# A change to a kernel

A Trainium2 kernel in Tile. Each change is traced through the code before it is run; then its result is given, and at the end why.

## The inputs

From the reference program:

~~~python
D_MODEL = 1024
BATCH = 1
SEQ = 512
DEPTH = 1
N_META = 16
HEAD_DIM = 64
N_Q_HEADS = D_MODEL // HEAD_DIM
N_KV_HEADS = N_Q_HEADS // 4
Q_PER_KV = N_Q_HEADS // N_KV_HEADS
WINDOW = 128
BLOCK = 128
ATTN_WIDTH = N_Q_HEADS * HEAD_DIM
KV_WIDTH = N_KV_HEADS * HEAD_DIM
SSM_GROUP = 16
SSM_WIDTH = D_MODEL // 2
SSM_GROUPS = SSM_WIDTH // SSM_GROUP
SSM_STATE = 64
D_FF = ((8 * D_MODEL // 3 + 255) // 256) * 256
NORM_EPS = 1e-6
NEG_INF = -1e30
SPLITS = [ATTN_WIDTH, ATTN_WIDTH + KV_WIDTH, ATTN_WIDTH + 2 * KV_WIDTH,
          ATTN_WIDTH + 2 * KV_WIDTH + SSM_WIDTH,
          ATTN_WIDTH + 2 * KV_WIDTH + SSM_WIDTH + D_MODEL]
IN_WIDTH = SPLITS[-1] + D_MODEL
DEPTH_2 = 2
CHUNK = 64
Q_BLOCK = 128
PLE_DIM = 256
MLA_HEADS = 16
MLA_Q_LORA = D_MODEL // 2
MLA_KV_LORA = D_MODEL // 4
MLA_NOPE = 128
MLA_ROPE = 64
MLA_V = 128
ROPE_THETA = 10000.0
GLA_HEADS = 4
GLA_QK = D_MODEL // 2
GLA_VD = D_MODEL
GLA_DK = GLA_QK // GLA_HEADS
GLA_DV = GLA_VD // GLA_HEADS
def setup_inputs(seed=0):
    out = dict(first_inputs(seed))
    for name, value in second_inputs(seed + 1).items():
        if name != "x":
            out[name + "_2"] = value
    return out
def setup_inputs(seed=0):
    import zlib
    import numpy as np
    out = dict(_drawn_inputs(seed))
    spreads = {}
    factors = {'ffn1_norm': 7.078,
     'mix_norm': 8.0,
     'attn_sinks': 8.0,
     'ssm_a_re': 64.0,
     'ssm_a_im': 3.994,
     'ssm_log_step': 4.087,
     'ssm_b_re': 5.618,
     'ssm_b_im': 5.635,
     'ssm_c_re': 5.594,
     'ssm_c_im': 5.57,
     'ffn2_norm': 8.0,
     'final_norm': 3.138,
     'mla_q_norm_2': 8.0,
     'mla_kv_norm_2': 8.0,
     'mla_w_uq_2': 3.306,
     'mla_w_uk_2': 3.645,
     'gla_b_a_2': 6.144,
     'gla_o_norm_2': 40.145,
     'ln1_g_2': 4.588,
     'ln1_b_2': 4.424,
     'ln2_g_2': 4.331,
     'ln2_b_2': 4.477,
     'ffn_conv_b_2': 8.0,
     'ple_b_gate_2': 64.0}
    for name, (base, spread) in spreads.items():
        noise = np.random.default_rng([zlib.crc32(name.encode()), seed]).standard_normal(out[name].shape)
        drawn = base * np.exp(spread * noise) if base else spread * noise
        out[name] = __import__('jax').numpy.asarray(drawn.astype(out[name].dtype))
    for name, factor in factors.items():
        out[name] = (out[name] * factor).astype(out[name].dtype)
    return out
~~~

## The kernel

This version passes the check below. Parts that the changes do not touch are left out, as marked.

~~~python
# ... lines 1 to 4 stand in the diff
import concourse.bass as bass
import concourse.tile as tile
from concourse import bass_utils, mybir
F32 = mybir.dt.float32
F32R = mybir.dt.float32r
I32 = mybir.dt.int32
AF = mybir.ActivationFunctionType
ALU = mybir.AluOpType
AX = mybir.AxisListType
PSUM = bass.MemoryType.PSUM
DRAM = bass.MemoryType.DRAM
P = 128
D = 1024
KD = D // P
S = 512
NM = 16
T1 = S + NM
# ... lines 22 to 27 stand in the diff
        self.n = 0
    def add(self, name, n):
        self.col[name] = self.n
        self.n += n
VEC = Vecs()
for _n, _c in (("ffn1_norm", 8), ("mix_norm", 8), ("ffn2_norm", 8), ("final_norm", 8),
               ("mla_q_norm", 4), ("mla_kv_norm", 2), ("ln1_g", 16), ("ln1_b", 16), ("ln2_g", 16), ("ln2_b", 16),
# ... lines 35 to 38 left out
def build(nc, tc, A, out):
    with ExitStack() as es:
        body(nc, tc, A, out, es)
def body(nc, tc, A, out, es):
    cp = es.enter_context(tc.tile_pool(name="cp", bufs=1))
    wp = es.enter_context(tc.tile_pool(name="wp", bufs=2))
    sm = es.enter_context(tc.tile_pool(name="sm", bufs=2))
    zp = es.enter_context(tc.tile_pool(name="zp", bufs=1))
    psp = {}
    dr = es.enter_context(tc.tile_pool(name="dr", bufs=1, space=DRAM))
    V, SC, GP, PE = nc.vector, nc.scalar, nc.gpsimd, nc.tensor
    def tt(o, a, b, op, e=None):
        return (e or V).tensor_tensor(o, a, b, op=op)
    def mul(o, a, b, e=None):
        return tt(o, a, b, ALU.mult, e)
    def add(o, a, b, e=None):
        return tt(o, a, b, ALU.add, e)
    def sub(o, a, b, e=None):
        return tt(o, a, b, ALU.subtract, e)
    def ts(o, a, s1, s2=None, op0=ALU.mult, op1=ALU.add, e=None):
        if s2 is None:
            return (e or V).tensor_scalar(o, a, s1, None, op0=op0)
        return (e or V).tensor_scalar(o, a, s1, s2, op0=op0, op1=op1)
    def stt(o, a, s, b, op0, op1):
        return V.scalar_tensor_tensor(o, a, s, b, op0=op0, op1=op1)
    def act(o, a, f, **kw):
        return SC.activation(o, a, f, **kw)
    def chain(op, prev):
        if prev is None:
            return op()
        with tc.issue_after(prev.ins):
            return op()
    def psm():
        return psp["pool"].tile([P, 2, 512], F32, tag="mm", name="mm", bufs=3)
    def pss(tag="b"):
        tag = tag if tag in psp["tags"] else "b" if "b" in psp["tags"] else "s"
        return psp["pool"].tile([P, 512], F32, tag=tag, name="ps_" + tag, bufs=psp["tags"][tag])
    def banks(**tags):
        if psp:
            psp["cm"].__exit__(None, None, None)
        psp["cm"] = tc.tile_pool(name=f"ps{len(woff)}", bufs=1, space=PSUM)
        psp["pool"] = psp["cm"].__enter__()
        psp["tags"] = tags
# ... lines 82 to 102 stand in the diff
        raw = wp.tile([P, 1024], F32, tag="raw", name="raw", bufs=2)
        nc.sync.dma_start(raw[:, :n], A[name][off:off + P * n].rearrange("(p n) -> p n", p=P))
        hi = wp.tile([P, 1024], F32R, tag="whi", name="whi", bufs=5)
        lo = wp.tile([P, 1024], F32R, tag="wlo", name="wlo", bufs=5)
        chain(lambda: act(hi[:, :n], raw[:, :n], AF.Copy), hold.get("act"))
        chain(lambda: sub(lo[:, :n], raw[:, :n], hi[:, :n].bitcast(F32)), hold.get("dve"))
        ready.setdefault(name, []).append((hi, lo))
    def wload(name, n):
        if not ready.get(name):
            fetch(name, n)
        return ready[name].pop(0)
    C528 = ((0, 264), (264, 528))
    C512 = ((16, 528),)
    CS = ((0, 512),)
    def mm3(o, w, c, m0, x, cols, m=P):
        kt = len(x)
        for k in range(kt):
            a = k * c + m0
# ... lines 121 to 128 stand in the diff
        return o[:m]
    def nat(ws, c, m0, n, x, t0, m):
        o = pss()
        kt = len(x)
        kw_ = kt // len(ws)
# ... lines 134 to 141 stand in the diff
    def rsqrt(v, shape, scale, eps):
        x = sm.tile([P, 8], F32, name="rs_x")[:, :shape]
        y = sm.tile([P, 8], F32, name="rs_y")[:, :shape]
        t = sm.tile([P, 8], F32, name="rs_t")[:, :shape]
        u = sm.tile([P, 8], F32, name="rs_u")[:, :shape]
        if scale is None:
            x = v
        else:
            ts(x, v, scale, eps)
        ts(y.bitcast(I32), x.bitcast(I32), -0.5, float(0x5F3759DF))
        mul(t, y, y)
        mul(t, t, x)
        ts(u, t, 0.375, -1.25)
        mul(u, u, t)
        stt(y, u, 1.875, y, ALU.add, ALU.mult)
        mul(t, y, y)
        mul(t, t, x)
        ts(u, t, -0.5, 1.5)
        mul(y, y, u)
        return y
    def split_scaled(src, g, k, n):
        zh = zp.tile([P, n], F32R, name=f"zh{k}")
        zl = zp.tile([P, n], F32R, name=f"zl{k}")
        act(zh, src, AF.Copy, scale=g)
        stt(zl, src, g, zh.bitcast(F32), ALU.mult, ALU.subtract)
        return zh, zl
    def sumsq(tiles):
        acc = zp.tile([P, T1], F32, name="acc")
        n = tiles[0].shape[1]
        for k, t in enumerate(tiles):
            if k == 0:
                act(acc[:, :n], t, AF.Square)
            else:
                sq = zp.tile([P, T1], F32, name="sq", bufs=2)
                act(sq[:, :n], t, AF.Square)
                add(acc[:, :n], acc[:, :n], sq[:, :n], None if k == len(tiles) - 1 else GP)
        return acc[:, :n]
# ... lines 179 to 208 stand in the diff
        w = n // na
        v = lambda t: t.rearrange("p (a n) -> p a n", a=na)
        mc = tuple((c0 - cols[0][0], c1 - cols[0][0]) for c0, c1 in cols)
        def down(mids):
            seg = len(mids)
            nt = 8 // seg
            for c in range(8 // nt):
                w2 = wload(w2n, 1024)
                for mo in range(nt):
                    k = c * nt + mo
                    p2 = proj(w2, nt * P, mo * P, mids, mc)[:, :na, :w]
                    stt(v(hs[k]), p2, 0.5, v(hs[k]), ALU.mult, ALU.add)
        pend = None
        for si, seg in enumerate(SEGS):
            mids = []
            for _ in range(seg):
                p1 = proj(wload(w1n, 1024), P, 0, z, cols)[:, :na, :w]
# ... lines 226 to 235 left out
                last = sub(ml, b, mh.bitcast(F32))
# ... lines 237 to 256 left out
    def sincos(pool, x, sh, tag):
        hp = math.pi / 2
        c1 = 1.5703125
# ... lines 260 to 263 left out
        ts(k, k, MAGIC, op0=ALU.subtract)
# ... lines 265 to 273 left out
        ts(cs, cs, 1.0, op0=ALU.add)
        ts(u, k, 0.25, MAGIC)
        ts(u, u, MAGIC, op0=ALU.subtract)
# ... lines 277 to 296 left out
        ts(k, k, MAGIC, op0=ALU.subtract)
# ... lines 298 to 302 left out
        ts(o, o, 1.0, op0=ALU.add)
        ts(k, k, 127.0, op0=ALU.add)
        V.tensor_copy(ki, k)
        ts(ki, ki, 23, op0=ALU.logical_shift_left)
        mul(o, o, ki.bitcast(F32))
        return o
    def cmul(orr, oi, ar, ai, br, bi, t0, t1, e=None):
# ... lines 310 to 315 left out
    def ssm_params(sp):
# ... lines 317 to 324 left out
        t0 = sp.tile(sh, F32, name="st0")
# ... lines 326 to 364 left out
        va = lambda t: t[:, :512].rearrange("p (a c) -> p a c", c=32)
# ... lines 366 to 377 left out
        for hf in range(2):
# ... lines 379 to 423 left out
            for q in range(2):
                bst = sp.tile([P, 4, 2, P], F32, name="bst")
                for hh in range(2):
                    pt = pss()
# ... lines 428 to 444 left out
    def ssm_quarter(q, sp):
# ... lines 446 to 451 left out
        M = sp.tile([P, 4, P], F32, name="M")
# ... lines 453 to 469 left out
        t0, t1, t2, t3 = (sp.tile(sh, F32, name=f"sq{i}") for i in range(4))
        for hf in range(2):
            pb = [pss(), pss()]
# ... lines 473 to 484 left out
        V.tensor_tensor_scan(fl(t1), fl(rho), fl(t0), 0.0, op0=ALU.mult, op1=ALU.add)
        V.tensor_tensor_scan(fl(t3), fl(rho), fl(t2), 0.0, op0=ALU.mult, op1=ALU.add)
# ... lines 487 to 491 left out
        add(t2, t2, t3, GP)
        py = pss()
        for a in range(4):
            o = py[:, a * P:(a + 1) * P]
            PE.matmul(o, M[:, a], U[:, a, 4:], start=True, stop=False)
            PE.matmul(o, G[:, 0, a * P:(a + 1) * P], t0[:, a, 3:131], start=False, stop=False)
            PE.matmul(o, G[:, 1, a * P:(a + 1) * P], t2[:, a, 3:131], start=False, stop=True)
        y0 = sp.tile([P, 512], F32, name="y0", tag="sq1")
        y1 = sp.tile([P, 512], F32, name="y1", tag="sq3")
        act(y0, py, AF.Square)
        ts(y0, y0, 0.044715, 1.0)
        mul(y0, y0, py)
        act(y0, y0, AF.Tanh, scale=math.sqrt(2 / math.pi))
        stt(y1, y0, 1.0, py, ALU.add, ALU.mult)
        yd = y_d[q * P:(q + 1) * P].rearrange("(a e c) (j m) -> e j c a m", a=4, e=2, j=4)
        for e in range(2):
            for j in range(4):
# ... lines 509 to 514 stand in the diff
        swiglu(ph, z, R, C528, T1, "ffn1_w1", "ffn1_w3", "ffn1_w2", h, lambda: next(par, None))
        fetch("w_in", 1024)
    def dump(tiles, n):
        od = out.rearrange("(k p t) -> k p t", p=P, t=n)
        for k, t in enumerate(tiles):
            nc.sync.dma_start(od[k], t)
    z, r, R = rms_operand(h, "mix_norm", 1.0 / D, 1e-6)
    hr = [t[:, NM:] for t in h]
    Rr = R[:, NM:]
    mask = cp.tile([P, 272 + 144], F32, name="mask")
    nc.sync.dma_start(mask, A["mask"])
    sink = cp.tile([P, 16], F32, name="sink")
    nc.sync.dma_start(sink, A["sinks"])
    with tc.tile_pool(name="m1", bufs=1) as mp:
        att = mp.tile([P, 8, S], F32, name="att")
        with tc.tile_pool(name="m2", bufs=1) as ap_:
# ... lines 531 to 553 left out
            for j in range(5):
                c0, m = (0, NM) if j == 0 else (NM + (j - 1) * P, P)
# ... lines 556 to 581 left out
            def scores1(u):
                pp, n = u
                W = 144 if n == 0 else 272
# ... lines 585 to 587 left out
                sc = [ap_.tile([P, 4, 272], F32, name="sc", bufs=3) for _ in range(2)]
                st = [[sm.tile([P, 4], F32, name=f"at{j}{s_}", bufs=2) for j in range(3)] for s_ in range(2)]
                for i in range(4):
                    pq = [pss("q"), pss("q")]
# ... lines 592 to 614 left out
            def turn1(u):
                pp, n = u
                W = 144 if n == 0 else 272
                sc, mt = live.pop(u)
# ... lines 619 to 624 left out
                for s_ in range(2):
                    pT = ap_.tile([P, 2, 512], F32, name="pT", bufs=2)
                    for j in range(1 if n == 0 else 0, 2):
                        pt = pss("t")
                        c0 = W - P if j else NM
# ... lines 630 to 637 left out
            def values1(u):
                pp, n = u
# ... lines 640 to 657 left out
                    gate(zp.tile([P, T1], F32, name="acc" if ui == 5 else "sq", bufs=1 if ui == 5 else 2)[:, :S])
# ... lines 659 to 664 left out
        with tc.tile_pool(name="m3", bufs=2) as gp_:
# ... lines 666 to 677 left out
            for i in range(8):
# ... lines 679 to 681 left out
                stt(ga, ga, 1.0, att[:, i], ALU.add, ALU.mult)
                wg = wload("glu", 1024)
                qa = proj(wg, 256, 0, yo, CS)
                qb = proj(wg, 256, P, yo, CS)
                gb = gp_.tile([P, S], F32, name="gb")
                act(gb, qb[:, 0], AF.Tanh, scale=0.5)
                stt(gb, gb, 1.0, qa[:, 0], ALU.add, ALU.mult)
                stt(gs, gs, 1.0, gb, ALU.add, ALU.mult)
                stt(ga, gs, 0.5, ga, ALU.mult, ALU.add)
                gh = gp_.tile([P, S], F32R, name=f"gh{i}", bufs=1)
                gl = gp_.tile([P, S], F32R, name=f"gl{i}", bufs=1)
                act(gh, ga, AF.Copy)
                sub(gl, ga, gh.bitcast(F32))
                mg.append((gh, gl))
            for k in range(8):
                p = proj(wload("w_out", 1024), P, 0, mg, CS)
# ... lines 698 to 703 stand in the diff
    sinT = rp.tile([P, S], F32, name="sinT")
    mmask = rp.tile([P, 4, S], F32, name="mmask")
    def rope_tables(tp):
        yield
        pi = tp.tile([P, S + 4], I32, name="pi")
        nc.sync.dma_start(pi, A["pos"])
        pf = tp.tile([P, S], F32, name="pf")
        V.tensor_copy(pf, pi[:, :S])
        ts(pf, pf, vcol("inv_freq", 0))
        sn, cs = sincos(tp, pf, [P, S], "rt")
        V.tensor_copy(cosT, cs)
        ts(sinT, sn, vcol("rope_sign", 0))
        ts(pi, pi, 6, op0=ALU.arith_shift_right)
        pc = tp.tile([P, S + 4], F32, name="pc")
        V.tensor_copy(pc, pi)
        for b in range(4):
            ts(mmask[:, b], pc[:, :S], pc[:, S + b:S + b + 1], NEG, ALU.is_gt, ALU.mult)
    z, _, R = rms_operand(hr, "ffn2_norm", 1.0 / D, 1e-6)
    with tc.tile_pool(name="rt", bufs=1) as tp, tc.tile_pool(name="f2", bufs=2) as ph:
        rope = rope_tables(tp)
        swiglu(ph, z, R, CS, S, "ffn2_w1", "ffn2_w3", "ffn2_w2", hr, lambda: next(rope, None))
    fetch("mla_in", 1024)
    fetch("mla_in", 1024)
# ... lines 727 to 736 stand in the diff
            self.aq = zp.tile([P, T1], F32, name="acc")[:, :S]
            self.ad = pool.tile([P, S], F32, name="ad", bufs=1)
        def put(self, k, m):
            x = self.xs[k]
            if k == 0:
                stt(x, x, self.a, m, ALU.mult, ALU.add)
                pc = pss("s")
# ... lines 744 to 791 stand in the diff
        zl = zp.tile([P, S], F32R, name=f"zl{k}")
        act(zh, x, AF.Copy)
        sub(zl, x, zh.bitcast(F32))
        return zh, zl
    def conv_ffn(li, xs, a, mixer):
        with tc.tile_pool(name=f"cf{li}", bufs=2) as ph:
            pt, pp = [], []
            for k in range(2):
                t = ph.tile([P, S], F32, name="pt", tag="pg")
                nc.sync.dma_start(t, A["pT"].rearrange("(l k p t) -> l k p t", l=2, p=P, t=S)[li, k])
                th = ph.tile([P, S], F32R, name=f"pth{k}", bufs=1)
                tl = ph.tile([P, S], F32R, name=f"ptl{k}", bufs=1)
# ... lines 804 to 822 stand in the diff
            z = close(norm, "ln1", "w_up")
            norm = Norm(ph, xs, 1.0)
            def up(j):
                ts_ = []
                for half in range(2):
                    c = li * 132 + half * NF + j
                    p = proj(wload("w_up", 1024), P, 0, z, CS)[:, 0]
                    t = ph.tile([P, S], F32, name=f"cv{half}")
                    act(t, p, AF.Identity, scale=vcol("conv_w", c + 88), bias=vcol("conv_b", li * 44 + half * NF + j))
                    stt(t[:, 1:], p[:, :S - 1], vcol("conv_w", c + 44), t[:, 1:], ALU.mult, ALU.add)
                    stt(t[:, 2:], p[:, :S - 2], vcol("conv_w", c), t[:, 2:], ALU.mult, ALU.add)
                    ts_.append(t)
                u, g = ts_
                act(g, g, AF.Gelu_apprx_tanh)
                mul(u, u, g, GP if j < NF - 1 else None)
                mh = ph.tile([P, S], F32R, name="mh", bufs=9)
                ml = ph.tile([P, S], F32R, name="ml", bufs=9)
# ... lines 840 to 856 left out
            for si, seg in enumerate(SEGS):
                mids = []
                for _ in range(seg):
                    mids.append(up(j))
# ... lines 861 to 864 left out
                hold.clear()
            down(si, pend)
            hb = sm.tile([P, 8], F32, name="hb")
            ts(hb, vec[:, VEC.col["ple_b"] + li * 8:VEC.col["ple_b"] + li * 8 + 8], 0.5)
            z = close(norm, "ln2", "ple_g")
            for k in range(8):
                p = proj(wload("ple_g", 1024), P, 0, z, CS)[:, 0]
                t = ph.tile([P, S], F32, name="pg")
                act(t, p, AF.Tanh, scale=0.5, bias=hb[:, k:k + 1])
                stt(t, t, 1.0, pp[k], ALU.add, ALU.mult)
# ... lines 875 to 888 stand in the diff
            mul(o, x, cosT)
            for i in range(4):
                a, b = slice(32 * i, 32 * i + 32), slice(32 * (i ^ 1), 32 * (i ^ 1) + 32)
                mul(t[a], x[b], sinT[b])
            add(o, o, t)
        rotate(k1, k2, kr)
        kh = mp.tile([P, S], F32R, name="kh", bufs=1)
# ... lines 896 to 902 stand in the diff
                tl = mp.tile([P, S], F32R, name=f"{pre}l{k}", bufs=1)
                g = vcol(gname, k)
# ... lines 905 to 924 stand in the diff
                t = mp.tile([P, S], F32, name="qn", bufs=4)
                mul(t, proj(w, 256, e * P, oq, CS)[:, 0], Rq)
                d["q"].append(t)
                yield
            p = proj(wload("w_uq", 512), P, 0, oq, CS)[:, 0]
            qr = mp.tile([P, S], F32, name="qr", bufs=1)
            q2 = mp.tile([P, S], F32, name="q2", bufs=1)
            rotate(qr, q2, p)
            d["r"] = []
            for e in range(2):
                t = mp.tile([P, S], F32R, name=f"qr{e}")
                a, b = slice(64 * e, 64 * e + 64), slice(64 - 64 * e, 128 - 64 * e)
                act(t[a], qr[a], AF.Copy)
# ... lines 938 to 955 stand in the diff
                w = wload("mla_o", 1024)
                for mo in range(2):
                    k = c * 2 + mo
                    p = proj(w, 256, mo * P, [og[gi * 4 + i] for i in range(4)], CS)[:, 0]
                    if put:
                        put(k, p)
                    elif gi == 0:
                        stt(hr[k], hr[k], RT2, p, ALU.mult, ALU.add)
                    else:
                        add(hr[k], hr[k], p)
                    yield
        live = {}
        def scores(u):
# ... lines 969 to 977 left out
            sc = mp.tile([P, S], F32, name="sc", bufs=4)
# ... lines 979 to 985 left out
        def turn(u):
            hd_, b = u
            N = (b + 1) * P
            sc = live[u]
            pt = pss("t")
# ... lines 991 to 995 left out
        def values(u):
            hd_, b = u
            e, vt = hd_ % 2, pair[hd_ // 2]["v"]
            if b == 0:
                live[hd_] = pss("o")
            po, pT = live[hd_], live.pop(u)
            for kt in range(b + 1):
                PE.matmul(po[:, b * P:(b + 1) * P], vt[:, kt, e * P:(e + 1) * P], pT[:, kt * P:(kt + 1) * P],
                          start=(kt == 0), stop=(kt == b))
            if b == 3:
                oh = zp.tile([P, S], F32R, name=f"zh{hd_ % 8}")
                ol = zp.tile([P, S], F32R, name=f"zl{hd_ % 8}")
                act(oh, po, AF.Copy)
                sub(ol, po, oh.bitcast(F32))
                og[hd_] = (oh, ol)
        def take(gens, n):
            while n > 0 and gens:
                try:
                    next(gens[0])
# ... lines 1015 to 1021 stand in the diff
        pq, oq_ = [], []
        for i in range(nu + 2):
            if i < nu:
                if i % 8 == 0 and i // 8 + 1 < 8:
                    take(pq, 99)
                    pq.append(project(i // 8 + 1))
                scores(units[i])
            take(pq, 1)
            if 1 <= i <= nu:
                turn(units[i - 1])
            if i % 8 == 4:
                take(pq, 1)
            if i % 2 == 1:
                take(oq_, 1)
            if i >= 2:
                values(units[i - 2])
                if (i - 1) % 16 == 0 and i < nu:
                    oq_.append(output((i - 2) // 16))
# ... lines 1040 to 1046 stand in the diff
        nc.sync.dma_start(gc[:, :P + 2], A["gla_c"])
        on = mp.tile([P, D], F32, name="on", bufs=1)
        nc.sync.dma_start(on, A["gla_on"])
        wa2 = mp.tile([17, 512], F32, name="wa2", bufs=1)
        nc.sync.dma_start(wa2, A["gla_a2"])
        p = proj(wload("gla_a", 128), 16, 0, z, CS, m=16)[:, 0]
        aT = mp.tile([17, S], F32, name="aT", bufs=1)
        V.memset(aT, 1.0)
        act(aT[:16], p, AF.Copy)
        L = [mp.tile([P, 2, S], F32, name="L", tag="rg", bufs=4) for _ in range(2)]
        lm = [mp.tile([P, 2, S], F32, name="lm", tag="rg", bufs=4) for _ in range(2)]
        half = lambda t, b: t[b // 2][:, b % 2]
        for b in range(4):
            p = pss("s")
            PE.matmul(p, aT[:, b * P:(b + 1) * P], wa2)
            act(half(L, b), p, AF.Abs)
            ts(half(lm, b), p, 0.0, op0=ALU.min)
# ... lines 1064 to 1075 left out
        pd = pss("s")
# ... lines 1077 to 1090 left out
        vt = mp.tile([P, 4, D], F32, name="gv", bufs=1)
# ... lines 1092 to 1105 left out
        def recur(hh):
            hc = slice(hh * P, (hh + 1) * P)
            prev = None
            po[hh] = []
            for b in range(4):
# ... lines 1111 to 1116 left out
                for c in range(2):
                    n = 2 * b + c
                    s_ = mp.tile([P, 256], F32, name="S", bufs=6)
# ... lines 1120 to 1123 left out
                    prev = s_
# ... lines 1125 to 1175 left out
def chunked(w, kt, c):
    K, M = w.shape
    return np.ascontiguousarray(w.reshape(kt, P, M // c, c).transpose(2, 1, 0, 3)).reshape(-1)
# ... lines 1179 to 1184 left out
def arrays(I):
    f = {k: np.asarray(v) for k, v in I.items()}
    arr = {}
# ... lines 1188 to 1212 left out
    prev = np.where(kj > qi, 0, NEG).astype(np.float32)
# ... lines 1214 to 1216 left out
    ga_ = lambda x: x.reshape(16, 2, 64).transpose(1, 2, 0).reshape(P, 16)
    def blk(x):
        o = np.zeros((2, 64, 16, 2, 16), np.float32)
        x = x.reshape(16, 2, 64, 16)
        for e in range(2):
            o[e, :, :, e] = x[:, e].transpose(1, 0, 2)
        return o.reshape(P, 512)
    ls = np.broadcast_to(f["ssm_log_step"][0][:, None], (32, 64))
    arr["ssm"] = np.concatenate([ga_(f["ssm_a_re"][0]), ga_(f["ssm_a_im"][0]), ga_(ls), blk(f["ssm_b_re"][0]), blk(f["ssm_b_im"][0]),
                                 blk(f["ssm_c_re"][0].transpose(0, 2, 1)), blk(f["ssm_c_im"][0].transpose(0, 2, 1))], 1)
    dm = np.zeros((2, 16, 16, 2, 16), np.float32)
    d = f["ssm_d"][0].reshape(16, 2, 16)
    for e in range(2):
        for c in range(16):
            dm[e, c, :, e, c] = d[:, e, c]
    arr["ssm_dm"] = dm.reshape(32, 512)
    pos = f["positions_2"][0]
# ... lines 1234 to 1240 stand in the diff
    arr["w_uq"] = np.concatenate([chunked(t[:, i], 4, t.shape[2]) for i in range(8) for t in (nope, rope)])
    wk, wv = (f["mla_w_%s_2" % n][0].reshape(256, 8, 256) for n in ("uk", "uv"))
    arr["w_ukv"] = chunked(np.concatenate([wk, wv], 2).reshape(256, 4096), 2, 512)
    arr["mla_o"] = segchunk(f["mla_w_o_2"][0], (4, 4, 4, 4))
    w = f["gla_w_in_2"][0]
    kvr = [segchunk(w[:, c:c + 256], (4, 4)) for c in (*range(1024, 2048, 256), *range(512, 1024, 256), *range(2048, 3072, 256))]
    arr["gla_in"] = np.concatenate([chunked(w[:, :512], 8, P)] + kvr)
    arr["gla_a"] = chunked(w[:, 3072:], 8, 16)
    arr["gla_o"] = chunked(f["gla_w_o_2"][0], 8, P)
    arr["gla_a2"] = np.concatenate([f["gla_w_a2_2"][0], f["gla_b_a_2"]], 0)
    arr["gla_on"] = np.broadcast_to(f["gla_o_norm_2"][0], (P, D))
# ... lines 1252 to 1255 left out
    arr["gla_c"] = np.concatenate([tri, ind], 1)
    wu = f["ffn_w_up_2"].reshape(2, D, 2, 22, P).transpose(0, 1, 3, 2, 4).reshape(2, D, 5632)
    arr["w_up"] = np.concatenate([chunked(wu[i], 8, P) for i in range(2)])
    arr["w_down"] = np.concatenate([segchunk(f["ffn_w_down_2"][i], SEGS) for i in range(2)])
    arr["ple_g"] = np.concatenate([chunked(f["ple_w_gate_2"][i], 8, P) for i in range(2)])
    arr["ple_p"] = np.concatenate([chunked(f["ple_w_proj_2"][i], 2, 512) for i in range(2)])
    arr["pT"] = f["p_2"][:, 0].transpose(0, 2, 1).reshape(-1)
    return {k: np.ascontiguousarray(v) for k, v in arr.items()}
def kernel(**inputs):
    nc = bacc.Bacc("TRN2", target_bir_lowering=False, num_devices=1)
    arr = arrays(inputs)
    A = {n: nc.dram_tensor(f"in_{n}_dram", a.shape, mybir.dt.from_np(a.dtype), kind="ExternalInput").ap() for n, a in arr.items()}
    o = nc.dram_tensor("out_0_dram", (D * S,), F32, kind="ExternalOutput").ap()
# ... lines 1269 to 1272 stand in the diff
~~~

## The check

Each version is built for the chip and then run in the instruction-level simulator with its race detector on. The run must end, and the outputs must be finite and agree with the reference within bounds. A version can fail by a data race, a semaphore race, a deadlock, NaN or inf, wrong values, a read of memory that it has not written, or a refusal by the build. The simulator fills memory that was never written with NaN and refuses most reads of bytes that still belong to an earlier tile. Tile gives a tile its slot at its first write; tiles of one tag take their slots in the order in which the code first writes them, while other ready work may be reordered; a deadlock over slots is found when the kernel is built. The race detector takes semaphore waits and drains, with what follows from them, as order. Queue order serves between TensorE's matmuls and transposes, except in the row-tile case below; on another engine it does not order a compute instruction's write after an earlier compute instruction's read, whatever the distance. It also counts as data races, when nothing orders them, two engines on one PSUM bank and 32-partition quadrant, reads included; two matmuls from different row tiles of one tiling mode into one bank and quadrant; and two Pool instructions in which different Q7 cores both read or both write the same 16 partitions, the cores being counted from each operand's start partition. A wait on an engine's compute instruction covers its earlier compute instructions. Most reads of SBUF or PSUM bytes last written under another tensor's name are refused, padding included.

## Change 1, to the kernel above

~~~diff
--- before.py
+++ after.py
@@ -1,4 +1,5 @@
 import math
+import os
 from contextlib import ExitStack
 import numpy as np
 import concourse.bacc as bacc
@@ -22,6 +23,7 @@
 DFF = 2816
 SEGS = (2, 4, 4, 4, 4, 4)
 NEG = -1e30
+UPTO = 99
 class Vecs:
     def __init__(self):
         self.col = {}
@@ -82,21 +84,21 @@
     woff = {}
     vec = cp.tile([P, VEC.n], F32, name="vec")
     nc.sync.dma_start(vec, A["vec"])
-    h = []
-    hd = A["hT"].rearrange("(k p t) -> k p t", p=P, t=T1)
-    for k in range(KD):
-        t = cp.tile([P, T1], F32, name=f"h{k}")
-        nc.sync.dma_start(t, hd[k])
-        h.append(t)
+    h = [cp.tile([P, T1], F32, name=f"h{k}") for k in range(KD)]
     ident = cp.tile([P, P], F32, name="ident")
-    nc.sync.dma_start(ident, A["ident"])
     ones = cp.tile([P, 1], F32, name="ones")
     V.memset(ones, 1.0)
+    onesd = cp.tile([P, 1], F32, name="onesd")
+    act(onesd, ones, AF.Copy, scale=1.0 / D)
     def vcol(name, k):
         c = VEC.col[name] + k
         return vec[:, c:c + 1]
     ready = {}
     hold = {}
+    last = {}
+    def behind(op):
+        with tc.issue_after(last["pe"].ins):
+            return op()
     def fetch(name, n):
         off = woff.get(name, 0)
         woff[name] = off + P * n
@@ -121,8 +123,8 @@
             wh, wl = w[0][:, a:a + m], w[1][:, a:a + m]
             for j, (lhs, r) in enumerate(((wh, 0), (wh, 1), (wl, 0))):
                 for i, (c0, c1) in enumerate(cols):
-                    PE.matmul(o[:, i, :c1 - c0], lhs, x[k][r][:, c0:c1],
-                              start=(k == 0 and j == 0), stop=(k == kt - 1 and j == 2))
+                    last["pe"] = PE.matmul(o[:, i, :c1 - c0], lhs, x[k][r][:, c0:c1],
+                                           start=(k == 0 and j == 0), stop=(k == kt - 1 and j == 2))
     def proj(w, c, m0, x, cols, m=P):
         o = psm() if len(cols) == 2 else pss().unsqueeze(1)
         mm3(o[:m], w, c, m0, x, cols, m)
@@ -134,8 +136,8 @@
         for k in range(kt):
             w, kk_ = ws[k // kw_], k % kw_
             for i, (a, b) in enumerate(((0, 0), (1, 0), (0, 1))):
-                PE.matmul(o[:m, :n], x[k][a][:, t0:t0 + m], w[b][:, kk_ * c + m0:kk_ * c + m0 + n],
-                          start=(k == 0 and i == 0), stop=(k == kt - 1 and i == 2))
+                last["pe"] = PE.matmul(o[:m, :n], x[k][a][:, t0:t0 + m], w[b][:, kk_ * c + m0:kk_ * c + m0 + n],
+                                       start=(k == 0 and i == 0), stop=(k == kt - 1 and i == 2))
         return o[:m, :n]
     def v2(t):
         return t.rearrange("p (a n) -> p a n", a=2)
@@ -179,30 +181,31 @@
     def bcast(r):
         pb = pss("s")
         for j in range(4):
-            PE.transpose(pb[:, j * P:(j + 1) * P], r[:, j:j + 1].to_broadcast([P, P]), ident)
+            last["pe"] = PE.transpose(pb[:, j * P:(j + 1) * P], r[:, j:j + 1].to_broadcast([P, P]), ident)
         return pb
-    def token_rsqrt(acc, scale, eps, R=None):
-        n = acc.shape[1]
-        m0 = n - S
+    def token_sums(acc):
+        m0 = acc.shape[1] - S
         pst = pss("s")
         if m0:
             V.memset(pst[:, 4:5], 1.0)
             PE.matmul(pst[:m0, 4:5], acc[:, :m0], ones)
         for j in range(4):
-            PE.matmul(pst[:, j:j + 1], acc[:, m0 + j * P:m0 + (j + 1) * P], ones)
-        r = rsqrt(pst[:, :5 if m0 else 4], 5 if m0 else 4, scale, eps)
-        if R is None:
-            R = zp.tile([P, T1], F32, name="R")
-        act(R[:, m0:n], bcast(r), AF.Copy)
+            last["pe"] = PE.matmul(pst[:, j:j + 1], acc[:, m0 + j * P:m0 + (j + 1) * P], ones)
+        return pst[:, :5 if m0 else 4]
+    def spread_rsqrt(r, R):
+        m0 = R.shape[1] - S
+        act(R[:, m0:], bcast(r), AF.Copy)
         if m0:
             pb = pss("s")
             PE.transpose(pb[:, :m0], r[:m0, 4:5].to_broadcast([m0, P]), ident[:m0, :m0])
             act(R[:, :m0], pb[:, :m0], AF.Copy)
-        return r, R[:, :n]
     def rms_operand(src, gname, scale, eps):
         z = [split_scaled(t, vcol(gname, k), k, t.shape[1]) for k, t in enumerate(src)]
         acc = sumsq(src)
-        r, R = token_rsqrt(acc, scale, eps)
+        pst = token_sums(acc)
+        r = rsqrt(pst, pst.shape[1], scale, eps)
+        R = zp.tile([P, T1], F32, name="R")[:, :acc.shape[1]]
+        spread_rsqrt(r, R)
         return z, r, R
     def swiglu(ph, z, R, cols, n, w1n, w3n, w2n, hs, hook=None):
         na = len(cols)
@@ -509,6 +512,12 @@
                 o = e * 64 + j * 16
                 nc.sync.dma_start(yd[e, j], y1[o:o + 16].rearrange("p (a m) -> p a m", a=4))
     banks(s=2)
+    hd = A["hT"].rearrange("(k p t) -> k p t", p=P, t=T1)
+    for k in range(KD):
+        nc.sync.dma_start(h[k], hd[k])
+        if k < 2:
+            fetch(("ffn1_w1", "ffn1_w3")[k], 1024)
+    nc.sync.dma_start(ident, A["ident"])
     z, _, R = rms_operand(h, "ffn1_norm", 1.0 / D, 1e-6)
     with tc.tile_pool(name="sp", bufs=1) as sp, tc.tile_pool(name="f1", bufs=2) as ph:
         par = ssm_params(sp)
@@ -698,6 +707,10 @@
                 stt(hr[k], p[:, 0], 0.5, hr[k], ALU.mult, ALU.add)
             fetch("ffn2_w1", 1024)
             fetch("ffn2_w3", 1024)
+    if UPTO == 3:
+        dump(hr, S)
+        psp["cm"].__exit__(None, None, None)
+        return
     rpc = tc.tile_pool(name="rp", bufs=1)
     rp = rpc.__enter__()
     cosT = rp.tile([P, S], F32, name="cosT")
@@ -727,10 +740,12 @@
     z, _, R = rms_operand(hr, "final_norm", 1.0 / D, 1e-6)
     for k in range(KD):
         stt(hr[k], hr[k], vcol("final_norm", k), R, ALU.mult, ALU.mult)
+    if UPTO == 4:
+        dump(hr, S)
+        psp["cm"].__exit__(None, None, None)
+        return
     oness = cp.tile([P, P], F32, name="oness")
     V.memset(oness, 1.0 / P)
-    onesd = cp.tile([P, 1], F32, name="onesd")
-    V.memset(onesd, 1.0 / D)
     class Norm:
         def __init__(self, pool, xs, a):
             self.p, self.xs, self.a = pool, xs, a
@@ -744,48 +759,59 @@
                 PE.matmul(pc, oness, x)
                 c = self.p.tile([P, S], F32, name="lc", bufs=1)
                 act(c, pc, AF.Copy)
-                for t in self.xs[1:]:
-                    stt(t, t, self.a, c, ALU.mult, ALU.subtract)
                 sub(x, x, c)
+                for i, t in enumerate(self.xs[1:]):
+                    if self.a == 1.0 and i > 0:
+                        sub(t, t, c, GP)
+                    else:
+                        stt(t, t, self.a, c, ALU.mult, ALU.subtract)
                 act(self.aq, x, AF.Square)
                 return
             add(x, x, m)
             sq = zp.tile([P, T1], F32, name="sq", bufs=2)[:, :S]
             act(sq, x, AF.Square)
             add(self.ad, self.ad if k > 1 else self.xs[0], x)
-            add(self.aq, self.aq, sq, None if k > KD - 3 else GP)
-        def stats(self):
-            pd, pq = pss(), pss("s")
-            for p, t in ((pd, self.ad), (pq, self.aq)):
+            add(self.aq, self.aq, sq, GP if k < 5 else None)
+        def sums(self):
+            self.d, self.q = pss(), pss("s")
+            for p, t in ((self.d, self.ad), (self.q, self.aq)):
                 for j in range(4):
-                    PE.matmul(p[:, j:j + 1], t[:, j * P:(j + 1) * P], onesd)
+                    last["pe"] = PE.matmul(p[:, j:j + 1], t[:, j * P:(j + 1) * P], onesd)
+        def factors(self):
             va = sm.tile([P, 4], F32, name="ln_va")
             mu = sm.tile([P, 4], F32, name="ln_mu")
-            act(va, pd[:, 0:4], AF.Square)
-            stt(va, pq[:, 0:4], 1e-5, va, ALU.add, ALU.subtract)
+            act(va, self.d[:, 0:4], AF.Square)
+            stt(va, self.q[:, 0:4], 1e-5, va, ALU.add, ALU.subtract)
             r = rsqrt(va, 4, None, None)
-            self.last = mul(mu, pd[:, 0:4], r)
+            self.last = mul(mu, self.d[:, 0:4], r)
+            return r, mu
+        def spread(self, r, mu):
             self.R, self.M = bcast(r), bcast(mu)
         def apply(self, g, b, li):
-            z = []
-            def low(k):
-                return sub(z[k][1], self.xs[k], z[k][0].bitcast(F32))
-            last = self.last
+            z, xs = [], self.xs
+            v = lambda k: (vcol(g, li * 8 + k), vcol(b, li * 8 + k))
+            def out(k, prev):
+                gk, bk = v(k)
+                if k % 2:
+                    act(xs[k], xs[k], AF.Identity, scale=gk, bias=bk)
+                else:
+                    prev = chain(lambda: ts(xs[k], xs[k], gk, bk), prev)
+                return chain(lambda: sub(z[k][1], xs[k], z[k][0].bitcast(F32)), prev)
+            prev = self.last
             with tc.high_priority():
-                for k, x in enumerate(self.xs):
+                for k, x in enumerate(xs):
                     zh = zp.tile([P, S], F32R, name=f"zh{k}")
                     zl = zp.tile([P, S], F32R, name=f"zl{k}")
                     z.append((zh, zl))
-                    gk, bk = vcol(g, li * 8 + k), vcol(b, li * 8 + k)
-                    last = chain(lambda: mul(x, x, self.R), last)
-                    last = chain(lambda: sub(x, x, self.M), last)
+                    prev = chain(lambda: mul(x, x, self.R), prev)
+                    prev = chain(lambda: sub(x, x, self.M), prev)
+                    gk, bk = v(k)
                     a = act(zh, x, AF.Identity, scale=gk, bias=bk)
                     if k > 0:
-                        last = chain(lambda: low(k - 1), last)
-                    last = chain(lambda: ts(x, x, gk, bk), last)
-                    if k == 1:
-                        hold["dve"], hold["act"] = last, a
-                chain(lambda: low(KD - 1), last)
+                        prev = out(k - 1, prev)
+                    if k == 3:
+                        hold["dve"], hold["act"] = prev, a
+                out(KD - 1, prev)
             return z
     def split(x, k):
         zh = zp.tile([P, S], F32R, name=f"zh{k}")
@@ -804,19 +830,22 @@
                 act(th, t, AF.Copy)
                 sub(tl, t, th.bitcast(F32))
                 pt.append((th, tl))
-            def embed():
+            def embed(w, mo):
+                p = proj(w, 512, mo * P, pt, CS)[:, 0]
+                t = ph.tile([P, S], F32, name=f"pp{len(pp)}", bufs=1)
+                act(t, p, AF.Copy, scale=0.5)
+                pp.append(t)
+            def close(norm, name, nxt):
                 w = wload("ple_p", 1024)
-                for mo in range(4):
-                    p = proj(w, 512, mo * P, pt, CS)[:, 0]
-                    t = ph.tile([P, S], F32, name=f"pp{len(pp)}", bufs=1)
-                    act(t, p, AF.Copy, scale=0.5)
-                    pp.append(t)
-            def close(norm, name, nxt):
-                fetch("ple_p", 1024)
                 for _ in range(3):
                     fetch(nxt, 1024)
-                norm.stats()
-                embed()
+                embed(w, 0)
+                behind(norm.sums)
+                behind(lambda: embed(w, 1))
+                r, mu = norm.factors()
+                behind(lambda: embed(w, 2))
+                behind(lambda: norm.spread(r, mu))
+                behind(lambda: embed(w, 3))
                 return norm.apply(name + "_g", name + "_b", li)
             norm = Norm(ph, xs, a)
             mixer(norm.put)
@@ -875,14 +904,17 @@
                 add(xs[k], xs[k], t)
             hold.clear()
     with tc.tile_pool(name="a2", bufs=2) as mp:
+        kr = mp.tile([P, S], F32, name="kr", tag="sc", bufs=4)
+        mul(kr, proj(wload("mla_in", 1024), P, 0, z, CS)[:, 0], R)
         cq, ckv = [], []
-        for i in range(6):
-            t = mp.tile([P, S], F32, name="cq", tag="qn" if i < 4 else "kn", bufs=4)
+        def latent(o, tag):
+            t = mp.tile([P, S], F32, name="cq", tag=tag, bufs=4)
             mul(t, proj(wload("mla_in", 1024), P, 0, z, CS)[:, 0], R)
-            (cq if i < 4 else ckv).append(t)
-        p = proj(wload("mla_in", 1024), P, 0, z, CS)[:, 0]
-        kr = mp.tile([P, S], F32, name="kr", tag="sc", bufs=4)
-        mul(kr, p, R)
+            o.append(t)
+        for _ in range(2):
+            latent(ckv, "kn")
+        for _ in range(2):
+            latent(cq, "qn")
         k1 = mp.tile([P, S], F32, name="k1", tag="sc", bufs=4)
         k2 = mp.tile([P, S], F32, name="k2", tag="sc", bufs=4)
         def rotate(o, t, x):
@@ -896,7 +928,7 @@
         kl = mp.tile([P, S], F32R, name="kl", bufs=1)
         act(kh, k1, AF.Copy)
         sub(kl, k1, kh.bitcast(F32))
-        def operand(tiles, gname, scale, pre):
+        def operand(tiles, gname, pre):
             o = []
             for k, t in enumerate(tiles):
                 th = mp.tile([P, S], F32R, name=f"{pre}h{k}", bufs=1)
@@ -905,20 +937,38 @@
                 act(th, t, AF.Copy, scale=g)
                 stt(tl, t, g, th.bitcast(F32), ALU.mult, ALU.subtract)
                 o.append((th, tl))
-            acc = sumsq(tiles)
-            Rk = mp.tile([P, S], F32, name=pre + "R", bufs=1)
-            r, _ = token_rsqrt(acc, scale, 1e-5, Rk)
-            rk = mp.tile([P, 4], F32, name=pre + "r", bufs=1)
-            V.tensor_copy(rk, r)
-            return o, rk, Rk
-        oq, _, Rq = operand(cq, "mla_q_norm", 1.0 / 512, "oq")
-        okv, rkv, Rkv = operand(ckv, "mla_kv_norm", 1.0 / 256, "ov")
-        mul(cosT, cosT, Rq)
-        mul(sinT, sinT, Rq)
+            return o
+        def inverse(pst, scale, pre):
+            r = mp.tile([P, 4], F32, name=pre + "r", bufs=1)
+            V.tensor_copy(r, rsqrt(pst, 4, scale, 1e-5))
+            return r
+        Rkv = mp.tile([P, S], F32, name="ovR", bufs=1)
+        Rq = mp.tile([P, S], F32, name="oqR", bufs=1)
+        okv = operand(ckv, "mla_kv_norm", "ov")
+        acc = sumsq(ckv)
+        pst = behind(lambda: token_sums(acc))
+        behind(lambda: latent(cq, "qn"))
+        rkv = inverse(pst, 1.0 / 256, "ov")
+        behind(lambda: spread_rsqrt(rkv, Rkv))
+        behind(lambda: latent(cq, "qn"))
+        oq = operand(cq, "mla_q_norm", "oq")
+        accq = sumsq(cq)
         scale = 192.0 ** -0.5
         pair = {}
         def project(pr_):
             d = pair[pr_] = {}
+            w = wload("w_ukv", 1024)
+            d["k"] = []
+            for e in range(2):
+                t = mp.tile([P, S], F32, name="kn", bufs=4)
+                mul(t, proj(w, 512, e * P, okv, CS)[:, 0], Rkv)
+                d["k"].append(t)
+                yield
+            vt = d["v"] = mp.tile([P, 4, 256], F32, name="vt")
+            for b in range(4):
+                p = nat([w], 512, 256, 256, okv, b * P, P)
+                act(vt[:, b], p, AF.Copy, scale=rkv[:, b:b + 1])
+                yield
             w = wload("w_uq", 1024)
             d["q"] = []
             for e in range(2):
@@ -938,18 +988,6 @@
                 sub(t[b], qr[a], t[a].bitcast(F32))
                 d["r"].append(t)
             yield
-            w = wload("w_ukv", 1024)
-            d["k"] = []
-            for e in range(2):
-                t = mp.tile([P, S], F32, name="kn", bufs=4)
-                mul(t, proj(w, 512, e * P, okv, CS)[:, 0], Rkv)
-                d["k"].append(t)
-                yield
-            vt = d["v"] = mp.tile([P, 4, 256], F32, name="vt")
-            for b in range(4):
-                p = nat([w], 512, 256, 256, okv, b * P, P)
-                act(vt[:, b], p, AF.Copy, scale=rkv[:, b:b + 1])
-                yield
         og = {}
         def output(gi, put=None):
             for c in range(4):
@@ -1015,7 +1053,15 @@
                     n -= 1
                 except StopIteration:
                     gens.pop(0)
-        take([project(0)], 99)
+        first = [project(0)]
+        behind(lambda: take(first, 4))
+        pst = behind(lambda: token_sums(accq))
+        rq = inverse(pst, 1.0 / 512, "oq")
+        behind(lambda: take(first, 3))
+        behind(lambda: spread_rsqrt(rq, Rq))
+        mul(cosT, cosT, Rq)
+        mul(sinT, sinT, Rq)
+        take(first, 99)
         banks(b=2, q=2, t=2, o=1, s=1)
         units = [(hd_, b) for hd_ in range(16) for b in range(4)]
         nu = len(units)
@@ -1040,7 +1086,15 @@
         take(oq_, 99)
         banks(b=6, s=2)
     rpc.__exit__(None, None, None)
+    if UPTO == 5:
+        dump(hr, S)
+        psp["cm"].__exit__(None, None, None)
+        return
     conv_ffn(0, hr, 1.0, lambda put: take([output(3, put)], 99))
+    if UPTO == 7:
+        dump(hr, S)
+        psp["cm"].__exit__(None, None, None)
+        return
     z = [split(x, k) for k, x in enumerate(hr)]
     with tc.tile_pool(name="g1", bufs=2) as mp:
         gc = mp.tile([P, 2 * P + 8], F32, name="gc", bufs=1)
@@ -1234,7 +1288,7 @@
     arr["pos"] = np.concatenate([np.broadcast_to(pos, (P, S)), pos.reshape(4, P).T], 1)
     w = f["mla_w_in_2"][0]
     x1, x2 = w[:, 768:800], w[:, 800:832]
-    arr["mla_in"] = chunked(np.concatenate([w[:, :768], x1, x2, x1, x2], 1), 8, P)
+    arr["mla_in"] = chunked(np.concatenate([x1, x2, x1, x2, w[:, 512:768], w[:, :512]], 1), 8, P)
     w = f["mla_w_uq_2"][0].reshape(512, 8, 2, 192)
     rope = w[..., 128:].reshape(512, 8, P)
     nope = w[..., :128].reshape(512, 8, 256)
@@ -1269,4 +1323,4 @@
     with tile.TileContext(nc, schedule_with_timeline_sim=True) as tc:
         build(nc, tc, A, o)
     r = bass_utils.run_bass_kernel_spmd(nc, [{f"in_{n}_dram": a for n, a in arr.items()}], core_ids=[0])
-    return np.ascontiguousarray(np.asarray(r.results[0]["out_0_dram"]).reshape(D, S).T)[None]
+    return r.results[0]["out_0_dram"]
~~~

### Trace

1. The hunks, in order.
 - `import os` and `UPTO = 99` are added. They touch no buffer.
 - The `h` tiles are declared early and their loads move below `banks(s=2)`. `ident`'s load moves too. `onesd` is now written from `ones` by ScalarE. `last` and `behind` are new.
 - `mm3`, `nat` and `bcast` record `last["pe"]`.
 - `token_rsqrt` is split into `token_sums` (PSUM tag s) and `spread_rsqrt` (tag s, destination R).
 - The start interleaves eight `h` loads with two weight fetches.
 - `UPTO` exits are added at 3, 4, 5 and 7.
 - In `Norm`, `put` moves some subtractions to Pool, `stats` becomes `sums`/`factors`/`spread`, and `apply` is reordered.
 - `embed` and `close` are interleaved, using tags b and s.
 - MLA: `kr` is first, then the `kn` latents, then the `qn` latents. `operand` is split, and `inverse` is new.
 - `project` makes k and v before q and r. The first project is taken in parts around `token_sums(accq)` and `spread_rsqrt(rq, Rq)`.
 - `mla_in` columns are reordered on the host.
 - `kernel` returns the flat `out_0_dram`.

2. Start of the kernel. Are `h`, `ident` and `onesd` written before they are read? The loop `nc.sync.dma_start(h[k], hd[k])` for k = 0..7 and the `ident` load precede `rms_operand(h, "ffn1_norm", ...)`. `act(onesd, ones, AF.Copy, scale=1.0 / D)` follows `V.memset(ones, 1.0)`. The value 1/1024 is exact. At k=0 `ffn1_w1` is fetched and at k=1 `ffn1_w3`; `wload` pops by name, so the first trip of `swiglu` finds both. `hold` is empty then, so `chain` just calls the op. Closed.

3. `UPTO` exits. `UPTO` is 99 and is compared with 3, 4, 5 and 7, so none is taken. Closed by the constant.

4. `rms_operand`. For T1 = 528, m0 = 16. `token_sums` returns five columns, and `R[:, :528]` is written in `[16:528]` and `[0:16]` by `spread_rsqrt`. For S, m0 = 0 and the whole 512 columns are written by `act(R[:, m0:], bcast(r), AF.Copy)`. Closed for these callers.

5. `Norm`. Is the Pool subtraction legal? `sub(t, t, c, GP)` reads `t` and `c`, both SBUF; `c` is the ScalarE copy of `pc`. The Trainium skill's PSUM page bars Pool from PSUM only, so that page does not bar this subtraction, which is likely legal. It runs only for a == 1.0, where t*a - c equals t - c. The t at k=1 stays on VectorE, which the next `add` needs first.

6. `close` and tag s, two slots. `sums` takes `self.q` (slot 0). `spread` takes R (slot 1) and M (slot 0 again). The last reader of `self.q` is `stt(va, self.q[:, 0:4], ...)` in `factors`, written before `spread`, and it waits on nothing later than the sums. No cycle. `self.d` is in tag b with six slots and is read by `factors`; the four `embed` outputs are copied out by ScalarE as they come. Closed.

7. `apply`. For each k the order is mul by R, sub M, `act(zh)`, then `out(k-1)`. For odd k, ScalarE scales `xs[k]` after `act(zh)` has read it. `out` subtracts `z[k][0]` from the scaled x. `out(7)` comes after the loop. All eight are covered.

8. MLA input order. The host concatenates `[x1, x2, x1, x2, w[:, 512:768], w[:, :512]]`, seven chunks of 128. The device takes kr (chunk 0), `ckv` twice (1, 2), `cq` twice (3, 4), then `cq` once after `token_sums` and once after `spread_rsqrt(rkv, Rkv)` (5, 6). The counts agree. `kn` holds 2 of 4 slots and `qn` 4 of 4. `acc` has one slot: `token_sums(acc)` is written before `sumsq(cq)` writes it again. `rkv` and `Rkv` are written before `project(0)` starts. Closed.

9. `Rq`. It is declared as `Rq = mp.tile([P, S], F32, name="oqR", bufs=1)`, and its only write is `behind(lambda: spread_rsqrt(rq, Rq))`. Who reads it before that? `project` contains `mul(t, proj(w, 256, e * P, oq, CS)[:, 0], Rq)` followed by `yield`, once per e. The yields of `project(0)` in the new order are:
 - k: e=0 is yield 1, e=1 is yield 2.
 - v: b=0..3 are yields 3, 4, 5, 6.
 - q: e=0 is yield 7, e=1 is yield 8.
 - r: yield 9.

10. The calls. `take(first, 4)` runs `next` four times: k0, k1, v0, v1. Then come `token_sums(accq)` and `rq = inverse(...)`. `take(first, 3)` runs `next` three times: v2, v3 and q0. Does `take` stop one short? Its loop is `while n > 0 and gens`, with `n -= 1` after each successful `next`; n goes 3, 2, 1, 0, so three yields are reached. The seventh `next` resumes after v3's yield, loads `w_uq`, runs the projection and executes the `mul` with `Rq` before reaching yield 7.

11. Is `Rq` covered by anything earlier at that moment? The old code filled it inside `operand` before any project. The new `operand` only makes the high and low pairs. `spread_rsqrt(rkv, Rkv)` writes another tile, named `ovR`. `spread_rsqrt(rq, Rq)` is the line after `take(first, 3)`. `behind` adds edges after the last matmul and cannot move that write ahead of an instruction traced earlier; the tracked dependency would place the write after the read. So the 512 columns of q for head 0 are multiplied by bytes never written under the name `oqR`. This holds on every schedule. A tile gets its slot at its first write, so the read even precedes the slot.

12. Remaining places. `mul(cosT, cosT, Rq)` and `mul(sinT, sinT, Rq)` come after the write and before yield 9's `rotate`, so they are right; q1 at yield 8 comes after too. Later projects read a filled `Rq`.

13. The return. `o` is still `(D * S,)` and the old code undid its layout with `.reshape(D, S).T[None]`. The new line returns the flat D-by-S order, while no other hunk changes how the output is written. The result would have another shape and element order than before, a second fault met only after the run ends.

14. Weighing. The read of `Rq` at q0 is certain and comes while the program is built or run. The flat return would come only at the comparison. The first failure should be reported as the read of an unwritten tile; NaN on the way would be its other face, should the read be let through.

Verdict before the run: it reads memory that it has not written, or goes out of bounds (chance of passing: 2 in 100).

### Result

The version read memory that it had not written, or went out of bounds.

~~~text
RuntimeError: Attempt to read data for sbuf tensor oqR_10543 (id: 1157) accessed memory that's potentially conflicting with
  - mh_9496 (line 236, 
~~~

## Trying a fix

Steps 10 and 11 found it: `oqR_10543`, id 1157, is `Rq`, read by q0's `mul` at the seventh `next`. The cut message puts `mh_9496`, line 236, on its bytes. Two yields must precede the spread. Step 13's return is mended too.

~~~diff
--- before.py
+++ after.py
@@ -1058,5 +1058,5 @@
         pst = behind(lambda: token_sums(accq))
         rq = inverse(pst, 1.0 / 512, "oq")
-        behind(lambda: take(first, 3))
+        behind(lambda: take(first, 2))
         behind(lambda: spread_rsqrt(rq, Rq))
         mul(cosT, cosT, Rq)
@@ -1324,3 +1324,3 @@
         build(nc, tc, A, o)
     r = bass_utils.run_bass_kernel_spmd(nc, [{f"in_{n}_dram": a for n, a in arr.items()}], core_ids=[0])
-    return r.results[0]["out_0_dram"]
+    return np.ascontiguousarray(np.asarray(r.results[0]["out_0_dram"]).reshape(D, S).T)[None]
~~~

Four and two yields finish k and v, which use only `Rkv` and `rkv`. `spread_rsqrt(rq, Rq)` then fills all 512 columns before q0, q1 and the scaled tables are used. No slot count changes: `take(first, 99)` still drains the generator. The restored return gives the layout that passed before. Remaining risk is a fault in the reordered `Norm` or in left-out lines that the stopped build hid. Chance of passing: 85 in 100.

The patched version passed the check.

The run bears out moving `spread_rsqrt(rq, Rq)` ahead of q0; the patched version was not run on a chip. The patch cures the fault, but the code now places q0's projection after the spread. A `yield` between that projection and its `mul` could keep it before the spread (not tried). "must precede" is too strong: at most two yields may. "use only" omits `okv` and weights. By the check it is the simulator that refuses such a read, so "the stopped build" should be the stopped run. The return line was not tested alone.

## Why change 1 failed

The deciding rule is that most reads of bytes that still belong to an earlier tile, this `mul`'s among them, are refused; it comes from the check and the message. Before the change, `operand` called `token_rsqrt(acc, scale, 1e-5, Rk)`, so `Rq` was full before `take([project(0)], 99)`, and the order of k, v and q inside `project` did not matter for it. A chip would be harmed, by the code: head 0's q would be scaled by another tile's leftover bytes (not run).

The trace in hindsight. Steps 9 and 10 decided it, with 11 closing the escape; recounted, their numbers hold. Step 11's "the read even precedes the slot" is an inference about slots; the message shows only that the bytes conflict with an earlier tile. Step 14 left open whether the build or the run would object; the message is a refused read and shows no NaN. The flat return of step 13 was not reached, and the patched version restores the old line, so no run shows what it alone would have done. The code of steps 2 to 8 stands in the patched version, whose pass agrees with them without testing any one alone.

To carry over. When a generator is advanced by counted `next` calls around a tile's first write, number its yields and check which reads run before the last one reached, since code ahead of a yield runs in that call. An `issue_after` wrapper does not move a later write ahead of them.
